# A change to a kernel

A Trainium2 kernel in raw Bass. Each change is traced through the code before it is run; then its result is given, and at the end why.

## The inputs

From the reference program:

~~~python
D_MODEL = 1024
BATCH = 1
SEQ = 128
DEPTH = 2
DEC_BATCH = 1
DEC_SEQ = 1024
PAST_LEN = 256
GRID_W = 64
HG_HEADS = 4
HG_DK = 64
HG_DV = 64
HG_QK = HG_HEADS * HG_DK
HG_W = HG_HEADS * HG_DV
DA_HEADS = 4
DA_DQK = 64
DA_DV = 2 * DA_DQK
DA_QK = 2 * DA_HEADS * DA_DQK
DA_W = DA_HEADS * DA_DV
HY_W = D_MODEL - HG_W - DA_W
HY_ORDER = 2
HY_SHORT = 3
HY_POS_EMB = 33
HY_HIDDEN = 64
HY_SHORT_DECAY_PCT = 0.3
HY_LONG_DECAY_PCT = 1.5
HY_TARGET = 1e-2
N_EXPERTS = 16
EC_CAPACITY_FACTOR = 2
D_FF_EXPERT = 1024
N_MOD = 6
CHUNK = 32
Q_BLOCK = 128
ROPE_BASE = 10000.0
NORM_EPS = 1e-6
IN_SIZES = (HG_QK, HG_QK, HG_QK, HG_W, HG_W, DA_QK, DA_QK, DA_W, (HY_ORDER + 1) * HY_W)
D_IN = 3 * HG_QK + 2 * HG_W + 2 * DA_QK + DA_W + (HY_ORDER + 1) * HY_W
kernel_name = 'hybrid_diffusion_step'
F32 = jnp.float32
~~~

The reference program's inputs, by name, type and shape:

~~~text
x_prompt: float32 [1, 128, 1024]
x_sample: float32 [1, 1024, 1024]
c: float32 [1, 1024]
cache_diff_k: float32 [1, 2, 4, 2, 256, 64]
cache_diff_v: float32 [1, 2, 4, 256, 128]
state_hgrn: float32 [1, 2, 2, 4, 64, 64]
c_ctx: float32 [1024]
norm_g: float32 [2, 2, 1024]
final_norm_g: float32 [1024]
w_mod: float32 [2, 1024, 6144]
b_mod: float32 [2, 6144]
w_in: float32 [2, 1024, 3584]
w_out: float32 [2, 1024, 1024]
hgrn_lb_logits: float32 [2, 2, 256]
hgrn_norm_g: float32 [2, 64]
diff_lambda: float32 [2, 4, 64]
diff_subln_g: float32 [2, 128]
hy_conv_w: float32 [2, 3, 768]
hy_conv_b: float32 [2, 768]
hy_filt_w1: float32 [2, 33, 64]
hy_filt_b1: float32 [2, 64]
hy_filt_w2: float32 [2, 64, 64]
hy_filt_b2: float32 [2, 64]
hy_filt_w3: float32 [2, 64, 1024]
hy_filt_freq: float32 [2, 2, 64]
hy_skip: float32 [2, 2, 256]
w_router: float32 [2, 1024, 16]
w_gate: float32 [2, 16, 1024, 1024]
w_up: float32 [2, 16, 1024, 1024]
w_down: float32 [2, 16, 1024, 1024]
~~~

## The kernel

This version passes the check below. Parts that the changes do not touch are left out, as marked.

~~~python
import math
from contextlib import ExitStack, contextmanager
import numpy as np
import concourse.bass as bass
from concourse import mybir
F32 = mybir.dt.float32
U32 = mybir.dt.uint32
I32 = mybir.dt.int32
ALU = mybir.AluOpType
ACT = mybir.ActivationFunctionType
AX = mybir.AxisListType
P = 128
D = 1024
KD = D // P
LAT, CTX = 1024, 128
TOK = LAT + CTX
NT = TOK // P
LT = LAT // P
DEPTH = 2
PAST = 256
D_IN = 3584
NMOD = 6
# ... lines 23 to 25 left out
HYW = 256
HID = 64
POS = 33
E = 16
# ... lines 30 to 34 left out
LEVELS = [64, 32, 16, 8, 4, 2, 1]
TC = 384
LAM_INIT = [0.8 - 0.6 * math.exp(-0.3 * l) for l in range(DEPTH)]
class Count:
    def __init__(self, sem):
        self.sem, self.n = sem, 0
    def done(self, ins):
        self.n += 1
        ins.then_inc(self.sem, 1)
        return self.n
    def then_wait(self, engine, ins):
        self.done(ins)
        engine.wait_ge(self.sem, self.n)
@contextmanager
def stage(nc, m, *names):
    with ExitStack() as ctx:
        sems = {n: ctx.enter_context(nc.semaphore(n)) for n in names if n[:3] != "sw_"}
        sems.update({n: m.sw_sems[n] for n in names if n[:3] == "sw_"})
        with nc.Block() as block:
            yield block, sems
        soft = [n for n in names if n[:3] == "sw_"]
        if soft:
            nc.gpsimd.dma_reset()
            nc.all_engine_barrier()
        for s in sems.values():
            nc.sync.sem_clear(s)
        nc.all_engine_barrier()
# ... lines 62 to 76 left out
def project_and_recur(nc, m, l):
# ... lines 78 to 117 left out
    with stage(nc, m, *HG_NAMES, *PR_NAMES, *AT_NAMES) as (block, s):
# ... lines 119 to 202 left out
        def _(pe):
# ... lines 204 to 220 left out
            def turn_keys(i):
# ... lines 222 to 224 left out
                src = (m.E if i < 2 else m.X)[:, i % 2]
# ... lines 226 to 472 left out
        def _(dve):
# ... lines 474 to 572 left out
            def place(n):
# ... lines 574 to 583 left out
                half = (1 if d == 0 else 0) if lev < len(LEVELS) else lev - len(LEVELS)
# ... lines 585 to 643 left out
def attention(nc, m, l):
# ... lines 645 to 664 left out
    with stage(nc, m, "spectra_loaded", "z_loaded", "early_scores", "late_scores", "step", "peak", "early_probs", "late_probs", "ratio", "combined",
# ... lines 666 to 679 left out
        def _(pe):
            def score(cols, banks, qt, h, done):
# ... lines 682 to 686 left out
                last.then_inc(s[done], 1)
# ... lines 688 to 699 left out
            def turn(n, r):
# ... lines 701 to 711 left out
                last.then_inc(s["turned"], 1)
# ... lines 713 to 743 left out
        def _(dve):
            c = Count(s["ratio"])
            st = Count(s["step"])
            def maxima(n):
# ... lines 748 to 756 left out
                st.then_wait(dve, nc.vector.tensor_reduce(m.part[:, n % 2, 1, :], banks_late[:, :, :], AX.X, ALU.max,
# ... lines 758 to 760 left out
            def combine(n):
# ... lines 762 to 768 left out
                c.then_wait(dve, nc.vector.reciprocal(m.rsum[:, n, :], m.sums[:, n, 0, :]))
# ... lines 770 to 779 left out
        def _(act):
            def probs(n, late):
                if n >= (n_late if late else NJ):
                    return
                if not late:
                    act.wait_ge(s["peak"], n + 1)
                    if n >= 2:
                        act.wait_ge(s["turned"], first_round[n - 1])
# ... lines 788 to 794 left out
            def take(n, r):
# ... lines 796 to 798 left out
                act.wait_ge(s["turned"], first_round[n] + r + 1)
# ... lines 800 to 817 left out
MAGIC = 12582912.0
TWO_PI_HI = 6.28125
TWO_PI_LO = 2 * math.pi - 6.28125
PI_BELOW = 3.1415925
# ... lines 822 to 837 stand in the diff
    return "act" if kind == "lat" and ft % 2 else "dve"
def takes_done(o):
    return sum(taker(i) == taker(o) for i in range(o + 1))
def modulate_filter_norm(nc, m, l):
    NBUF, PC = 3, 512
    HB = NMOD * D // PC
    G = KD // 4
    HT = TOK // 2
# ... lines 846 to 857 stand in the diff
        def wait_taken(engine, o):
# ... lines 859 to 876 stand in the diff
            def load_units(slot, units):
                for i, u in enumerate(units):
                    sp.dma_start(m.funits[:, slot + i], m.d["dft_units"][u]).then_inc(s[f"unit{slot + i}"], 16)
            def load_x(t):
                if t < 3:
                    sp.wait_ge(s["taps_done"], 2 * len(TAP_PAIRS))
# ... lines 883 to 897 stand in the diff
            load_w(5)
# ... lines 899 to 902 left out
            sp.wait_ge(s["spectrum"], SPECTRA.index(("lat", 1, 3)) + 1)
# ... lines 904 to 907 left out
            for i in range(2):
                sp.dma_start(m.gate_dram[:, i * PC:(i + 1) * PC], m.gate_rows[32 * i:32 * i + 2, :])\
                    .then_inc(s["stored"], 16)
            load_w(10)
            sp.wait_ge(s["spectrum"], SPECTRA.index(("lat", 0, 3)) + 1)
# ... lines 913 to 917 left out
            for i, (n, edges) in enumerate(((1, 2), (0, 2), (3, 3), (2, 4))):
                if i == 3:
                    sp.wait_ge(s["transposed"], 2 * NT)
# ... lines 921 to 951 stand in the diff
                    if b - 1 not in GATE_BLOCKS:
                        turn(b - 1)
                    else:
                        pe.wait_ge(s["rows_kept"], b)
                pe.wait_ge(s[f"w_loaded{b % NBUF}"], 16 * (b // NBUF + 1))
                for k in range(G):
                    for j in range(4):
                        last = nc.tensor.matmul(m.ps[32 * j:32 * (j + 1), 3072:3584], m.cond32[:, j * G + k, :],
                                                m.wmod[:, b % NBUF, j * G + k, :], start=(k == 0), stop=(k == G - 1))
                last.then_inc(s["w_used"], 1)
            def hidden(layer):
# ... lines 963 to 970 left out
                last.then_inc(s["hidden"], 1)
            def taps(p):
                for dd in range(2):
                    w = m.hy_w3p[:, dd * 512:(dd + 1) * 512]
                    if p:
                        pe.wait_ge(s["taps"], 2 * p - 1 + dd)
# ... lines 977 to 981 left out
                    else:
                        for half, t in enumerate(TAP_PAIRS[p]):
                            r, c0 = slice(half * HID, (half + 1) * HID), t * P - half * HT
                            at = dd * 1024 + half * 512
# ... lines 986 to 1001 stand in the diff
                    pe.wait_ge(s["h_ready"], t)
                    pe.wait_ge(s["h_ready_act"], t)
                for k in range(KD):
                    last = nc.tensor.transpose(m.ps[:, 2048 + k * P:2048 + (k + 1) * P],
                                               m.xbuf3[:, t % 3, k * P:(k + 1) * P], m.ident[:, :])
# ... lines 1007 to 1024 stand in the diff
                else:
                    wait_taken(pe, o - 4)
                bank = slice((o % 4) * 512, (o % 4 + 1) * 512)
                if kind == "gate":
                    pe.wait_ge(s["rows_kept"], GATE_BLOCKS[-1] + 1)
# ... lines 1030 to 1035 stand in the diff
                        pe.wait_ge(s["table"], 32)
                    last = nc.tensor.matmul(m.ps[:, bank], m.ctx_table[:, n, :], m.fu[:, n, LT, :], start=True, stop=True)
# ... lines 1038 to 1042 left out
                else:
# ... lines 1044 to 1048 left out
                    for jt in range(4):
                        last = nc.tensor.matmul(m.ps[:, bank], m.funits[:, slot + jt // 2, jt % 2, ft * P:(ft + 1) * P],
# ... lines 1051 to 1057 stand in the diff
                act.wait_ge(s["w_used"], b + 1)
                if b - 2 in GATE_BLOCKS:
                    act.wait_ge(s["spectrum"], GATE + 1)
                elif b >= 2:
                    act.wait_ge(s["turned"], TURNED[b - 2])
                nc.scalar.activation(m.mod_rows[:, b % 2, :], m.ps[:, 3072:3584], ACT.Copy)\
                    .then_inc(s["rows_kept"], 1)
            def absolute(t):
# ... lines 1066 to 1073 stand in the diff
                    act.wait_ge(s[f"x_loaded{t % 3}"], 16 * (a + 1))
                    if t:
                        act.wait_ge(s["squared"], t)
# ... lines 1077 to 1079 left out
                nc.scalar.activation(m.rt[:, 3 * a:3 * a + 3], m.ms[:, 3 * a:3 * a + 3], ACT.Sqrt)\
                    .then_inc(s["root"], 1)
# ... lines 1082 to 1088 stand in the diff
                                                ACT.Identity, bias=m.mod[:, k, g:g + 1],
                                                scale=m.mod[:, KD + k, g:g + 1])
                last.then_inc(s["h_ready_act"], 1)
            act.wait_ge(s["biased"], 1)
            for layer in range(2):
                act.wait_ge(s["hidden"], layer + 1)
                nc.scalar.activation(m.hy_a[:, :], m.ps[:, 0:HT], ACT.Identity, bias=m.hy_bf[:, layer:layer + 1],
# ... lines 1096 to 1105 stand in the diff
                    act.wait_ge(s["spectrum"], o + 1)
                    nc.scalar.activation(m.spec[n][:, ft, :], m.ps[:, (o % 4) * 512:(o % 4 + 1) * 512], ACT.Copy)\
# ... lines 1108 to 1117 left out
        @block.vector
        def _(dve):
# ... lines 1120 to 1135 stand in the diff
                nc.vector.tensor_scalar(a, a, PI_BELOW, -PI_BELOW, ALU.min, ALU.max).then_inc(s["reduced"], 1)
            dve.wait_ge(s["decay_loaded"], 16)
            for p, pair in enumerate(TAP_PAIRS):
                a0, step, n = pair[0], pair[-1] - pair[0] or 1, len(pair)
                for dd in range(2):
                    dve.wait_ge(s["taps_done"], 2 * p + dd + 1)
                    tiles = slice(a0, pair[-1] + 1, step)
                    nc.vector.tensor_tensor(
# ... lines 1144 to 1153 stand in the diff
                dve.wait_ge(s["taps"], 2 * len(TAP_PAIRS))
                f, u = m.fu[0:1, 0, 0:NT:LT], m.fu[0:1, 1, 0:NT:LT]
# ... lines 1156 to 1170 stand in the diff
                nc.vector.tensor_scalar(m.ms[:, r], m.ss[:, r], 1.0 / D, EPS, ALU.mult, ALU.add).then_inc(s["mean"], 1)
                dve.wait_ge(s["root"], a + 1)
                nc.vector.reciprocal(m.rs[:, r], m.rt[:, r]).then_inc(s["inverse"], 1)
                dve.wait_ge(s["inverse"], a + 1)
                for t in range(3 * a, 3 * a + 3):
                    nc.vector.tensor_scalar(m.xbuf3[:, t % 3], m.xbuf3[:, t % 3], m.rs[:, t:t + 1], None, ALU.mult)\
                        .then_inc(s["row_normed"], 1)
# ... lines 1178 to 1189 stand in the diff
                bank = slice((o % 4) * 512, (o % 4 + 1) * 512)
                if kind == "gate":
                    dve.wait_ge(s["gate_bias"], 16)
                    for i in range(2):
                        r = slice(32 * i, 32 * i + 2)
                        last = nc.vector.tensor_tensor(m.gate_rows[r, :], m.ps[r, bank], m.gate_bias[r, :], ALU.add)
# ... lines 1196 to 1201 stand in the diff
                else:
                    out = m.spec[n][:, ft, :] if kind == "lat" else m.f_ctx[:, n, :]
                    nc.vector.tensor_copy(out, m.ps[:, bank]).then_inc(s["taken_dve"], 1)
            def edges(o):
                kind, n, ft = SPECTRA[o]
                if (kind, n) == ("ctx", 1):
                    dve.wait_ge(s["taken_dve"], takes_done(o))
# ... lines 1209 to 1213 left out
                dve.wait_ge(s["taken_dve"], takes_done(o))
                row = m.spec[n][0:1, 0, :]
                if n == 1:
                    for i in (1, 2):
                        c.done(nc.vector.tensor_copy(m.f_mid[:, i, :], m.spec[1][:, 0, :]))
                    dve.wait_ge(s["step"], c.n)
                    nc.vector.tensor_scalar(row, row, 0.5, None, ALU.mult).then_inc(s["edge"], 1)
                elif n == 0:
                    c.then_wait(dve, nc.vector.tensor_copy(m.f_mid[:, 0, :], m.spec[0][:, 0, :]))
                    nc.vector.tensor_scalar(row, row, 0.5, None, ALU.mult).then_inc(s["edge"], 1)
                elif n == 3:
                    for i, sign in ((1, 0.5), (2, -0.5)):
                        c.done(nc.vector.tensor_scalar(m.f_mid[0:1, i, :], row, sign, None, ALU.mult))
                    dve.wait_ge(s["step"], c.n)
# ... lines 1228 to 1230 left out
            for o in range(len(SPECTRA)):
                if o == SPECTRA.index(("lat", 0, 0)):
                    dve.wait_ge(s["absolute"], 6)
                if o == SPECTRA.index(("lat", 3, 0)):
                    dve.wait_ge(s["absolute"], NT)
# ... lines 1236 to 1238 left out
                if o == 0:
# ... lines 1240 to 1249 stand in the diff
                    rows(ROWS_AT[o])
# ... lines 1251 to 1274 stand in the diff
    half = LT // 2
    return x[:, 0:LAT].rearrange("p (j n two) -> p two j n", two=2, n=P)[:, t // half, t % half]
def conv_weights(m, j, both=False):
# ... lines 1278 to 1282 left out
def mix_and_norm(nc, m, l):
# ... lines 1284 to 1298 left out
    with stage(nc, m, *(f"unit{u}" for u in range(8)), *(f"inv{u}" for u in range(8)), *(f"z{j}" for j in range(3, 6)),
# ... lines 1300 to 1307 left out
        def _(sp):
# ... lines 1309 to 1316 left out
            for n, src in enumerate(("dft_cos_ctx", "dft_sin_ctx", "dft_sin_t_ctx")):
                sp.dma_start(m.ctab[:, n, :], m.d[src]).then_inc(s["ctx_loaded"], 16)
# ... lines 1319 to 1328 left out
            for h in range(2):
                sp.dma_start(m.wo[:, :, h * 512:(h + 1) * 512], w[h]).then_inc(s[f"w_loaded{h}"], 16)
# ... lines 1331 to 1333 left out
            for t in range(NT + 2):
                if t < NT:
# ... lines 1336 to 1338 left out
                    if t >= 3:
                        sp.wait_ge(s[f"stored{t % 3}"], 16 * (t // 3))
# ... lines 1341 to 1349 left out
        def _(pe):
# ... lines 1351 to 1409 left out
            def turn(ct):
# ... lines 1411 to 1414 left out
                last.then_inc(s["turned"], 1)
# ... lines 1416 to 1456 left out
            def turn_x(t):
# ... lines 1458 to 1515 left out
        def _(act):
# ... lines 1517 to 1563 left out
            def keep(q):
                act.wait_ge(s["routed"], q + 1)
                nc.scalar.activation(m.by_expert[:, q * TC:(q + 1) * TC], m.ps[:, 3072:3072 + TC], ACT.Copy)\
                    .then_inc(s["routed_kept"], 1)
# ... lines 1568 to 1631 left out
                def add(out, x, op):
                    dve.wait_ge(s["product"], p.n)
                    p.then_wait(dve, nc.vector.tensor_tensor(out, out, x, op))
# ... lines 1635 to 1739 left out
def route_and_experts(nc, m, l):
# ... lines 1741 to 1744 left out
    with stage(nc, m, "centred", "exps", "aff", "turned", "aff_t", "found", "cast", "rev_loaded", "sel_turned", "sel_kept",
# ... lines 1746 to 1783 left out
        def _(pe):
# ... lines 1785 to 1827 left out
            for e in range(E):
# ... lines 1829 to 1876 left out
                pe.sem_inc(s["w_down1_used"], 1)
# ... lines 1878 to 1895 left out
        def _(act):
            act.wait_ge(s["centred"], 1)
            nc.scalar.activation(m.aff[:, :, :], m.aff[:, :, :], ACT.Exp).then_inc(s["exps"], 1)
            act.wait_ge(s["turned"], 1)
# ... lines 1900 to 1926 left out
        def _(dve):
# ... lines 1928 to 1931 left out
            c.then_wait(dve, nc.vector.tensor_reduce(sm, lg, AX.X, ALU.max))
# ... lines 1933 to 1935 left out
            c.then_wait(dve, nc.vector.tensor_reduce(sm, m.aff[:, :, :], AX.X, ALU.add))
            c.then_wait(dve, nc.vector.reciprocal(sm, sm))
            half = LT // 2
# ... lines 1939 to 2017 left out
def epilogue(nc, m):
    with stage(nc, m, *(f"x_loaded{t}" for t in range(NT)), "g_loaded", "squared", "mean", "root", "inverse", "gained",
# ... lines 2020 to 2023 left out
        def _(sp):
# ... lines 2025 to 2027 left out
            for t in range(NT):
                sp.wait_ge(s["gained"], t + 1)
                sp.dma_start(m.o["x"][t * P:(t + 1) * P, :], m.er_x[:, t]).then_inc(s["stored"], 16)
            sp.wait_ge(s["stored"], 16 * NT)
# ... lines 2032 to 2042 left out
        def _(dve):
            for a in range(NT // G):
# ... lines 2045 to 2049 left out
                nc.vector.reciprocal(m.rs[:, r], m.rt[:, r]).then_inc(s["inverse"], 1)
# ... lines 2051 to 2054 left out
                    nc.vector.scalar_tensor_tensor(m.er_x[:, t], m.er_x[:, t], m.rs[:, t:t + 1], gain,
                                                   ALU.mult, ALU.mult).then_inc(s["gained"], 1)
# ... lines 2057 to 2062 stand in the diff
    m.d = d
    m.o = outs
    with ExitStack() as ctx:
        def sb(name, shape, dt=F32):
            return ctx.enter_context(nc.sbuf_tensor(name, shape, dt))
        m.ps = ctx.enter_context(nc.psum_tensor("ps", [P, 8 * 512], F32))
        m.ident = sb("ident", [P, P])
        m.ones = sb("ones", [P, P])
# ... lines 2071 to 2078 stand in the diff
        m.dec = sb("dec", [P, 4, NT])
        m.lb = sb("lb", [P, 36])
# ... lines 2081 to 2084 left out
        def view(at, *dims):
            n = int(np.prod(dims))
            assert at + n <= ARENA, (at, dims)
            a = arena[:, at:at + n]
            names = "abcd"[:len(dims)]
            if len(dims) == 1:
                return a
            return a.rearrange(f"p ({' '.join(names)}) -> p {' '.join(names)}", **dict(zip(names, dims)))
        m.view = view
# ... lines 2094 to 2103 left out
        m.X = view(36388, 2, TOK)
# ... lines 2105 to 2112 left out
        m.hsq, m.gate = view(22528, NT, 256), view(24832, NT, 256)
# ... lines 2114 to 2140 left out
        m.c_yr = view(50468, HYW)
        m.alt = sb("alt_sb", [P, 1])
# ... lines 2143 to 2153 stand in the diff
        m.xn = view(15360, 3, D)
# ... lines 2155 to 2180 left out
        m.wbuf = view(24576, 6, KD, 512)
# ... lines 2182 to 2189 stand in the diff
        m.f_rest, m.f_mid = view(27904, 6 * 512), view(27904, 3, 512)
        m.f_ctx, m.f_nyq = view(29440, 2, 512), view(30464, 512)
        m.funits = view(30976, 4, 2, LAT // 2)
        m.mag = view(35072, 2, 2, 512)
# ... lines 2194 to 2200 stand in the diff
        m.x_in = lambda l: m.x_dram if l else d["x"]
        m.gate_dram = nc.dram_tensor("mix_gate", (2, D), F32, kind="Internal").ap()
# ... lines 2203 to 2205 left out
        m.sw_sems = {n: ctx.enter_context(nc.semaphore(n)) for n in
# ... lines 2207 to 2215 left out
def prologue(nc, m):
    with stage(nc, m, "loaded") as (block, s):
        @block.sync
        def _(sp):
            sp.dma_start(m.cond[:, :, :], m.d["cond"]).then_inc(s["loaded"], 16)
            sp.dma_start(m.row_number[:, :], m.d["row_number"]).then_inc(s["loaded"], 16)
            sp.dma_start(m.ident[:, :], m.d["ident"]).then_inc(s["loaded"], 16)
            sp.dma_start(m.select[:, :], m.d["select"]).then_inc(s["loaded"], 16)
            sp.dma_start(m.alt[:, :], m.d["alt"]).then_inc(s["loaded"], 16)
# ... lines 2225 to 2233 left out
def host_arrays(i):
    f = np.float32
    a = {}
    a["x"] = np.concatenate([i["x_sample"][0], i["x_prompt"][0]], axis=0)
# ... lines 2238 to 2249 stand in the diff
    a["layer_const"] = np.array([[min(l, 1), (min(l, 1) - 1) * 1e30, LAM_INIT[l], 1 - LAM_INIT[l]]
# ... lines 2251 to 2270 left out
    a["cache_k"] = i["cache_diff_k"][0]
# ... lines 2272 to 2282 stand in the diff
    lo, hi = math.log(1e-2) / 1.5, math.log(1e-2) / 0.3
    deltas = np.linspace(lo, hi, HYW, dtype=f)
    pos_parts, decay_parts = [], []
    for name, length in (("lat", LAT), ("ctx", CTX)):
# ... lines 2287 to 2325 left out
def kernel(**inputs):
# ... lines 2327 to 2330 left out
    ins = {n: nc.dram_tensor("in_" + n, a.shape, mybir.dt.from_np(a.dtype), kind="ExternalInput").ap()
# ... lines 2332 to 2337 left out
~~~

## The check

Each version is built for the chip and then run in the instruction-level simulator with its race detector on. The run must end, and the outputs must be finite and agree with the reference within bounds. A version can fail by a data race, a semaphore race, a deadlock, NaN or inf, wrong values, a read of memory that it has not written, or a refusal by the build. The simulator fills memory that was never written with NaN and refuses most reads of bytes that still belong to an earlier tile.

## Change 1, to the kernel above

~~~diff
--- before.py
+++ after.py
@@ -822,16 +822,15 @@
 def filter_outputs():
     def lat(n):
         return [("lat", n, ft) for ft in range(LT // 2)]
-    return lat(1) + [("ctx", 0, 0), ("ctx", 1, 0), ("alt", 1, 0), ("gate", 0, 0)] + lat(0) + [("alt", 0, 0)] + lat(3) + lat(2)
+    return lat(1) + [("ctx", 0, 0), ("ctx", 1, 0), ("alt", 1, 0), ("gate", 0, 0)] + lat(0) + [("alt", 0, 0), ("sum", 0, 0)] + lat(3) + lat(2)
 SPECTRA = filter_outputs()
 TAP_PAIRS = ((4,), (0, 5), (1, 6), (2, 7), (3, 8))
 MAG_ORDER = [0, 8, 4, 5, 6, 7, 1, 2, 3]
-AFTER = {0: [("mod", 4)], 2: [("sum", 0), ("sum", 8), ("mod", 5)], 3: [("x", 0)], 4: [("x", 1), ("sum", 4), ("sum", 5)],
-         5: [("x", 2)], 6: [("sum", 6), ("sum", 7)], 7: [("mod", 6)], 8: [("sum", 1), ("sum", 2)], 9: [("mod", 7)],
-         10: [("x", 3), ("sum", 3)], 11: [("x", 4), ("mod", 8)], 12: [("x", 5)], 13: [("mod", 9)],
+AFTER = {0: [("mod", 3)], 1: [("mod", 4)], 3: [("mod", 5), ("x", 0)], 5: [("x", 1)], 6: [("x", 2)], 7: [("mod", 6)],
+         9: [("mod", 7)], 10: [("x", 3)], 11: [("x", 4), ("mod", 8)], 13: [("x", 5), ("mod", 9)],
          15: [("x", 6), ("mod", 10)], 16: [("x", 7)], 17: [("x", 8), ("mod", 11)], 19: [("turn", 11)]}
-ABS_AT = {3: (4, 5), 5: (6, 7), 7: (1, 2), 9: (3,)}
-SQUARES_AT = {0: 0, 7: 1, 13: 2}
+ABS_AT = {0: (4,), 1: (5,), 2: (6,), 3: (7,), 4: (1,), 6: (2,), 8: (3,)}
+SQUARES_AT = {1: 0, 7: 1, 13: 2}
 ROWS_AT = {2: 0, 8: 1, 14: 2}
 def taker(o):
     kind, n, ft = SPECTRA[o]
@@ -846,12 +845,10 @@
     GATE_BLOCKS = (4, 5)
     GATE = SPECTRA.index(("gate", 0, 0))
     TURNED = {b: i + 1 for i, b in enumerate(x for x in range(HB) if x not in GATE_BLOCKS)}
-    SUM0 = 3584 + 2 * NMOD * KD
     fold, unfold = m.fu[:, 0], m.fu[:, 1]
-    small = 5 + 3
-    with stage(nc, m, *(f"w_loaded{b}" for b in range(NBUF)), "w_used", "rows_kept", "turned", "mod_read", "step",
-               "cond_ready", "mod_small", "conv_loaded", "small_loaded", "decay_loaded", "w3_folded", "biased", "hidden",
-               "argued", "reduced", "sine", "taps_done", "taps", "absolute", "magnitude", "summed", "edge_rows",
+    with stage(nc, m, *(f"w_loaded{b}" for b in range(NBUF)), "w_used", "rows_kept", "turned", "mod_kept", "mod_shaped", "step",
+               "cond_ready", "mod_small", "small_loaded", "pos_loaded", "decay_loaded", "w3_folded", "biased", "hidden",
+               "argued", "reduced", "sine", "taps_done", "taps", "absolute", "magnitude", "added", "edge_rows",
                "evens_summed", "table", "unit0", "unit1", "unit2", "unit3", "spectrum", "taken_dve", "taken_act", "edge",
                "gate_bias", "gate_rows", "stored", "x_loaded0", "x_loaded1", "x_loaded2", "squared", "mean", "root",
                "inverse", "row_normed", "transposed", "h_ready", "h_ready_act", "next_w") as (block, s):
@@ -859,18 +856,13 @@
             engine.wait_ge(s[f"taken_{taker(o)}"], takes_done(o))
         @block.sync
         def _(sp):
-            for dst, src in ((m.hy_pos[0:POS, :], m.d["pos_all"]), (m.hy_w1[0:POS, :], m.d["hy_w1"][l]),
-                             (m.hy_w2[0:HID, :], m.d["hy_w2"][l]), (m.hy_w2[HID:P, :], m.d["hy_w2"][l]),
-                             (m.hy_w3[0:HID, :], m.d["hy_w3"][l]), (m.hy_w3[HID:P, :], m.d["hy_w3"][l]),
-                             (m.hy_bf[0:HID, :], m.d["hy_bf"][l]), (m.hy_bf[HID:P, :], m.d["hy_bf"][l])):
-                sp.dma_start(dst, src).then_inc(s["small_loaded"], 16)
+            sp.dma_start(m.hy_pos[0:POS, :], m.d["pos_all"]).then_inc(s["pos_loaded"], 16)
+            sp.dma_start(m.hy_small[:, :], m.d["hy_small"][l]).then_inc(s["small_loaded"], 16)
             w = m.d["w_mod"][l].rearrange("(k p) (b n) -> b p k n", p=P, n=PC)
             sp.dma_start(m.wmod[:, 0], w[0]).then_inc(s["w_loaded0"], 16)
-            sp.dma_start(m.b_mod[:, :], m.d["b_mod"][l]).then_inc(s["mod_small"], 16)
-            sp.dma_start(m.norm_g[:, :], m.d["norm_g"][l]).then_inc(s["mod_small"], 16)
+            sp.dma_start(m.decay[:, :, :], m.d["decay_all"]).then_inc(s["decay_loaded"], 16)
             sp.dma_start(m.wmod[:, 1], w[1]).then_inc(s["w_loaded1"], 16)
-            sp.dma_start(m.decay[:, :, :], m.d["decay_all"]).then_inc(s["decay_loaded"], 16)
-            sp.dma_start(m.wmod[:, 2], w[2]).then_inc(s["w_loaded2"], 16)
+            sp.dma_start(m.layer_small[:, :], m.d["layer_small"][l]).then_inc(s["mod_small"], 16)
             def load_w(b):
                 sp.wait_ge(s["w_used"], b - NBUF + 1)
                 sp.dma_start(m.wmod[:, b % NBUF], w[b]).then_inc(s[f"w_loaded{b % NBUF}"], 16)
@@ -883,15 +875,14 @@
                 else:
                     sp.wait_ge(s["transposed"], 2 * (t - 2))
                 sp.dma_start(m.xbuf3[:, t % 3], m.x_in(l)[t * P:(t + 1) * P, :]).then_inc(s[f"x_loaded{t % 3}"], 16)
+            load_units(0, (2, 3))
+            sp.dma_start(m.wmod[:, 2], w[2]).then_inc(s["w_loaded2"], 16)
             load_w(3)
-            load_units(0, (2, 3))
             load_w(4)
             for t in range(3):
                 load_x(t)
             sp.wait_ge(s["w3_folded"], 2)
             sp.dma_start(m.gate_bias[:, :], m.d["gate_bias"][l]).then_inc(s["gate_bias"], 16)
-            for dst, src in ((m.hy_cw, "hy_conv_w"), (m.hy_cb, "hy_conv_b"), (m.hy_skip, "hy_skip")):
-                sp.dma_start(dst[:, :], m.d[src][l]).then_inc(s["conv_loaded"], 16)
             sp.dma_start(m.ctx_table[:, 0, :], m.d["dft_cos_ctx"]).then_inc(s["table"], 16)
             sp.dma_start(m.ctx_table[:, 1, :], m.d["dft_sin_ctx"]).then_inc(s["table"], 16)
             load_units(2, (0, 1))
@@ -921,31 +912,44 @@
                     for b in range(2):
                         sp.dma_start(m.Wr[:, b], w_in_block(m, l, b)).then_inc(s["next_w"], 16)
                 sp.wait_ge(s["edge"], edges)
-                for ft in (2, 3):
-                    wait_taken(sp, SPECTRA.index(("lat", n, ft)))
-                sp.dma_start(f[:, n * 2048:(n + 1) * 2048], m.spec[n].rearrange("p f c -> p (f c)"))\
-                    .then_inc(s["stored"], 16)
+                for fts in ((0, 1, 2, 3),) if i < 3 else ((0, 1, 2), (3,)):
+                    for ft in fts[-2:]:
+                        wait_taken(sp, SPECTRA.index(("lat", n, ft)))
+                    sp.dma_start(f[:, n * 2048 + fts[0] * 512:n * 2048 + (fts[-1] + 1) * 512],
+                                 m.spec[n][:, fts[0]:fts[-1] + 1, :].rearrange("p f c -> p (f c)"))\
+                        .then_inc(s["stored"], 16)
                 if i == 2:
                     sp.dma_start(f[:, 4 * 2048:], m.f_rest).then_inc(s["stored"], 16)
-            sp.wait_ge(s["stored"], 16 * 7)
+            sp.wait_ge(s["stored"], 16 * 8)
             sp.wait_ge(s["next_w"], 32)
         @block.gpsimd
         def _(pool):
+            def add(i):
+                pool.wait_ge(s["magnitude"], i + 1)
+                first = m.mag[:, 0, 0] if i == 2 else m.mag_sum
+                if i > 2:
+                    pool.wait_ge(s["added"], i - 2)
+                nc.gpsimd.tensor_tensor(m.mag_sum, first, m.mag[:, i % 2 if i > 2 else 1, 0], ALU.add)\
+                    .then_inc(s["added"], 1)
+            add(2)
+            add(3)
             pool.wait_ge(s["edge_rows"], 1)
             for i, (a, b) in enumerate(((fold[:, 0], fold[:, 1]), (m.f_even, fold[:, 2]), (m.f_even, fold[:, 3]))):
                 if i:
                     pool.wait_ge(s["evens_summed"], i)
                 nc.gpsimd.tensor_tensor(m.f_even, a, b, ALU.add).then_inc(s["evens_summed"], 1)
+                add(4 + i)
+            add(7)
+            add(8)
         @block.tensor
         def _(pe):
             def turn(b):
                 pe.wait_ge(s["rows_kept"], b + 1)
-                if b == GATE_BLOCKS[-1] + 1:
-                    pe.wait_ge(s["mod_read"], 1)
+                if b:
+                    pe.wait_ge(s["mod_kept"], TURNED[b] - 1)
                 for q in range(PC // P):
-                    at = 3584 + (b * (PC // P) + q) * 2
-                    last = nc.tensor.matmul(m.ps[:, at:at + 2], m.mod_rows[:, b % 2, q * P:(q + 1) * P], m.select[:, :],
-                                            start=True, stop=True)
+                    last = nc.tensor.transpose(m.ps[:, 3584 + q * P:3584 + (q + 1) * P],
+                                               m.mod_rows[:, b % 2, q * P:(q + 1) * P], m.ident[:, :])
                 last.then_inc(s["turned"], 1)
             def modulate(b):
                 if b >= 1:
@@ -986,16 +990,6 @@
                             last = nc.tensor.matmul(m.ps[:, at:at + 512], m.hy_h[r, c0:c0 + P], w[r], start=True,
                                                     stop=True)
                     last.then_inc(s["taps_done"], 1)
-            def column_sums(t):
-                i = MAG_ORDER.index(t)
-                pe.wait_ge(s["magnitude"], i + 1)
-                if i == 0:
-                    pe.wait_ge(s["mod_read"], 1)
-                for n in range(4):
-                    at = SUM0 + 4 * t + n
-                    last = nc.tensor.matmul(m.ps[:, at:at + 1], m.mag[:, i % 2, 0, n * P:(n + 1) * P], m.ones[:, 0:1],
-                                            start=True, stop=True)
-                last.then_inc(s["summed"], 1)
             def turn_x(t):
                 pe.wait_ge(s["row_normed"], t + 1)
                 if t:
@@ -1007,18 +1001,18 @@
                     if k in (3, 7):
                         last.then_inc(s["transposed"], 1)
             pe.wait_ge(s["cond_ready"], 1)
-            pe.wait_ge(s["small_loaded"], 16 * small)
+            pe.wait_ge(s["pos_loaded"], 16)
+            pe.wait_ge(s["small_loaded"], 16)
             hidden(0)
-            modulate(0)
             pe.wait_ge(s["sine"], 1)
             hidden(1)
-            modulate(1)
+            modulate(0)
             pe.wait_ge(s["sine"], 2)
             pe.wait_ge(s["w3_folded"], 2)
             for p in range(len(TAP_PAIRS)):
                 taps(p)
                 if p in (1, 3):
-                    modulate(2 + p // 2)
+                    modulate(1 + p // 2)
             for o, (kind, n, ft) in enumerate(SPECTRA):
                 if o < 4:
                     pe.wait_ge(s["taps"], 2 * len(TAP_PAIRS))
@@ -1030,6 +1024,13 @@
                     for i, b in enumerate(GATE_BLOCKS):
                         last = nc.tensor.matmul(m.ps[32 * i:32 * i + E, bank], m.select_e[:, :], m.mod_rows[:, b % 2, :],
                                                 start=True, stop=True)
+                elif kind == "sum":
+                    pe.wait_ge(s["added"], LT - 1)
+                    for g, mag in enumerate((m.mag_sum, m.mag_ctx)):
+                        for n in range(4):
+                            at = bank.start + 4 * g + n
+                            last = nc.tensor.matmul(m.ps[:, at:at + 1], mag[:, n * P:(n + 1) * P], m.ones[:, 0:1],
+                                                    start=True, stop=True)
                 elif kind == "ctx":
                     if n == 0:
                         pe.wait_ge(s["edge_rows"], 1)
@@ -1051,7 +1052,7 @@
                                                 m.fu[:, part, 4 * par + jt, :], start=(jt == 0), stop=(jt == 3))
                 last.then_inc(s["spectrum"], 1)
                 for what, i in AFTER.get(o, ()):
-                    {"mod": modulate, "sum": column_sums, "x": turn_x, "turn": turn}[what](i)
+                    {"mod": modulate, "x": turn_x, "turn": turn}[what](i)
         @block.scalar
         def _(act):
             def keep(b):
@@ -1066,8 +1067,12 @@
                 i = MAG_ORDER.index(t)
                 p = [t in pair for pair in TAP_PAIRS].index(True)
                 act.wait_ge(s["taps"], 2 * p + 2)
-                if i >= 2:
-                    act.wait_ge(s["summed"], i - 1)
+                if i == 3:
+                    act.wait_ge(s["added"], 1)
+                elif i == 2:
+                    act.wait_ge(s["magnitude"], 2)
+                elif i > 3:
+                    act.wait_ge(s["added"], i - 3)
                 nc.scalar.activation(m.mag[:, i % 2], m.fu[:, :, t, :], ACT.Abs).then_inc(s["absolute"], 1)
             def squares(a):
                 for t in range(3 * a, 3 * a + 3):
@@ -1082,7 +1087,7 @@
             def shape_h(t):
                 g = 0 if t < LT else 1
                 if t == 0:
-                    act.wait_ge(s["mod_read"], 2)
+                    act.wait_ge(s["mod_shaped"], 1)
                 act.wait_ge(s["transposed"], 2 * t + 1)
                 for k in range(4):
                     last = nc.scalar.activation(m.hT[:, k, t * P:(t + 1) * P], m.ps[:, 2048 + k * P:2048 + (k + 1) * P],
@@ -1096,10 +1101,10 @@
                                      scale=m.hy_bf[:, 2 + layer:3 + layer]).then_inc(s["argued"], 1)
                 act.wait_ge(s["reduced"], layer + 1)
                 nc.scalar.activation(m.hy_h[:, :], m.hy_a[:, :], ACT.Sin).then_inc(s["sine"], 1)
-                keep(layer)
+            keep(0)
+            keep(1)
+            absolute(0)
             keep(2)
-            absolute(0)
-            keep(3)
             absolute(8)
             for o, (kind, n, ft) in enumerate(SPECTRA):
                 if taker(o) == "act":
@@ -1120,16 +1125,30 @@
             c = Count(s["step"])
             c.then_wait(dve, nc.vector.memset(m.cond32[:, :, :], 0.0))
             nc.vector.tensor_copy(m.cond32[:, :, 0:2], m.cond[:, :, :]).then_inc(s["cond_ready"], 1)
-            dve.wait_ge(s["small_loaded"], 16 * small)
+            dve.wait_ge(s["small_loaded"], 16)
             nc.vector.tensor_tensor(m.hy_bf[:, 0:2], m.hy_bf[:, 0:2], m.hy_bf[:, 2:4], ALU.mult).then_inc(s["biased"], 1)
             for dd, op in enumerate((ALU.add, ALU.subtract)):
                 nc.vector.tensor_tensor(m.hy_w3p[:, dd * 512:(dd + 1) * 512], m.hy_w3[:, 0:512], m.hy_w3[:, 512:1024], op)\
                     .then_inc(s["w3_folded"], 1)
+            def modulation(b):
+                dve.wait_ge(s["turned"], TURNED[b])
+                turned = m.ps[:, 3584:4096].rearrange("p (q j r) -> p q r j", q=PC // P, j=4)
+                nc.vector.tensor_reduce(m.mod[:, 4 * b:4 * b + 4, :], turned[:, :, 0:2, :], AX.X, ALU.add)\
+                    .then_inc(s["mod_kept"], 1)
+            def finish_modulation(j0, j1, norm):
+                if norm == 0:
+                    dve.wait_ge(s["mod_small"], 16)
+                dve.wait_ge(s["mod_kept"], TURNED[j1 // 4 - 1])
+                c.then_wait(dve, nc.vector.tensor_tensor(m.mod[:, j0:j1, :], m.mod[:, j0:j1, :],
+                                                         m.b_mod[:, j0:j1].unsqueeze(2).to_broadcast([P, j1 - j0, 2]),
+                                                         ALU.add))
+                sc = m.mod[:, (3 * norm + 1) * KD:(3 * norm + 2) * KD, :]
+                g = m.norm_g[:, norm * KD:(norm + 1) * KD].unsqueeze(2).to_broadcast([P, KD, 2])
+                nc.vector.scalar_tensor_tensor(sc, sc, 1.0, g, ALU.add, ALU.mult).then_inc(s["mod_shaped"], 1)
             a, k = m.hy_a[:, :], m.hy_k[:, :]
             for layer in range(2):
                 dve.wait_ge(s["argued"], layer + 1)
-                c.then_wait(dve, nc.vector.tensor_scalar(k, a, 1.0 / (2 * math.pi), None, ALU.mult))
-                c.then_wait(dve, nc.vector.tensor_scalar(k, k, MAGIC, None, ALU.add))
+                c.then_wait(dve, nc.vector.tensor_scalar(k, a, 1.0 / (2 * math.pi), MAGIC, ALU.mult, ALU.add))
                 c.then_wait(dve, nc.vector.tensor_scalar(k, k, MAGIC, None, ALU.subtract))
                 c.then_wait(dve, nc.vector.scalar_tensor_tensor(a, k, -TWO_PI_HI, a, ALU.mult, ALU.add))
                 c.then_wait(dve, nc.vector.scalar_tensor_tensor(a, k, -TWO_PI_LO, a, ALU.mult, ALU.add))
@@ -1144,10 +1163,14 @@
                         m.fu[:, dd, tiles].rearrange("p t (o c) -> p t o c", c=HYW),
                         m.ps[:, dd * 1024:dd * 1024 + n * 512].rearrange("p (t o c) -> p t o c", t=n, c=HYW),
                         m.decay[:, tiles, :].unsqueeze(2).to_broadcast([P, n, 2, HYW]), ALU.mult).then_inc(s["taps"], 1)
+                if p == 2:
+                    modulation(0)
+            modulation(1)
             def magnitude(t):
                 i = MAG_ORDER.index(t)
                 dve.wait_ge(s["absolute"], i + 1)
-                nc.vector.tensor_tensor(m.mag[:, i % 2, 0], m.mag[:, i % 2, 0], m.mag[:, i % 2, 1], ALU.max)\
+                out = m.mag_ctx if t == LT else m.mag[:, i % 2, 0]
+                nc.vector.tensor_tensor(out, m.mag[:, i % 2, 0], m.mag[:, i % 2, 1], ALU.max)\
                     .then_inc(s["magnitude"], 1)
             def edge_rows():
                 dve.wait_ge(s["absolute"], 2)
@@ -1156,15 +1179,6 @@
                 c.then_wait(dve, nc.vector.tensor_scalar(f, f, 0.5, None, ALU.mult))
                 c.then_wait(dve, nc.vector.scalar_tensor_tensor(f, u, 0.5, f, ALU.mult, ALU.add))
                 nc.vector.tensor_copy(u, f).then_inc(s["edge_rows"], 1)
-            def modulation(j0, j1, norm):
-                nc.vector.tensor_tensor(m.mod[:, j0:j1, :],
-                                        m.ps[:, 3584 + 2 * j0:3584 + 2 * j1].rearrange("p (j g) -> p j g", g=2),
-                                        m.b_mod[:, j0:j1].unsqueeze(2).to_broadcast([P, j1 - j0, 2]), ALU.add)\
-                    .then_inc(s["mod_read"], 1)
-                dve.wait_ge(s["mod_read"], 2 * norm + 1)
-                sc = m.mod[:, (3 * norm + 1) * KD:(3 * norm + 2) * KD, :]
-                g = m.norm_g[:, norm * KD:(norm + 1) * KD].unsqueeze(2).to_broadcast([P, KD, 2])
-                nc.vector.scalar_tensor_tensor(sc, sc, 1.0, g, ALU.add, ALU.mult).then_inc(s["mod_read"], 1)
             def rows(a):
                 r = slice(3 * a, 3 * a + 3)
                 dve.wait_ge(s["squared"], 3 * a + 3)
@@ -1178,12 +1192,19 @@
             def shape_h(t):
                 g = 0 if t < LT else 1
                 if t == 0:
-                    dve.wait_ge(s["mod_read"], 2)
+                    dve.wait_ge(s["mod_shaped"], 1)
                 dve.wait_ge(s["transposed"], 2 * t + 2)
                 for k in range(4, 8):
                     last = nc.vector.tensor_scalar(m.hT[:, k, t * P:(t + 1) * P], m.ps[:, 2048 + k * P:2048 + (k + 1) * P],
                                                    m.mod[:, KD + k, g:g + 1], m.mod[:, k, g:g + 1], ALU.mult, ALU.add)
                 last.then_inc(s["h_ready"], 1)
+            def scale_conv_weights():
+                total, rn = m.hy_sum, m.hy_rn
+                c.then_wait(dve, nc.vector.reciprocal(rn, total))
+                nc.vector.tensor_tensor(m.hy_cw2, m.hy_cw[:, 0:12].rearrange("p (j k) -> p j k", k=3).unsqueeze(1)
+                                        .to_broadcast([P, 2, 4, 3]), rn.unsqueeze(3).to_broadcast([P, 2, 4, 3]), ALU.mult)
+                nc.vector.tensor_tensor(m.hy_cb2, m.hy_cb[:, 0:4].unsqueeze(1).to_broadcast([P, 2, 4]), rn, ALU.mult)
+                nc.vector.tensor_tensor(m.hy_skip2, m.hy_skip.unsqueeze(1).to_broadcast([P, 2, 4]), total, ALU.mult)
             def take(o):
                 kind, n, ft = SPECTRA[o]
                 dve.wait_ge(s["spectrum"], o + 1)
@@ -1196,6 +1217,13 @@
                         last.then_inc(s["gate_rows"], 1)
                     dve.wait_ge(s["gate_rows"], 2)
                     dve.sem_inc(s["taken_dve"], 1)
+                elif kind == "sum":
+                    for g, length in enumerate((LAT // 2, CTX)):
+                        at = bank.start + 4 * g
+                        c.done(nc.vector.tensor_scalar(m.hy_sum[:, g, :], m.ps[:, at:at + 4], float(length), None, ALU.mult))
+                    dve.wait_ge(s["step"], c.n)
+                    dve.sem_inc(s["taken_dve"], 1)
+                    scale_conv_weights()
                 elif kind == "alt":
                     out = m.f_mid[0:1, 0, :] if n == 0 else m.f_nyq[0:1, :]
                     nc.vector.tensor_scalar(out, m.ps[0:1, bank], 0.5, None, ALU.mult).then_inc(s["taken_dve"], 1)
@@ -1240,10 +1268,6 @@
                     magnitude(0)
                     magnitude(8)
                     edge_rows()
-                if o == 1:
-                    dve.wait_ge(s["mod_small"], 32)
-                    dve.wait_ge(s["turned"], TURNED[3])
-                    modulation(0, 2 * KD, 0)
                 for t in ABS_AT.get(o, ()):
                     magnitude(t)
                 if o in ROWS_AT:
@@ -1251,24 +1275,13 @@
                 for what, i in AFTER.get(o, ()):
                     if what == "x":
                         shape_h(i)
-            dve.wait_ge(s["summed"], NT)
-            dve.wait_ge(s["turned"], TURNED[HB - 1])
-            modulation(3 * KD, NMOD * KD, 1)
-            total, rn = m.hy_sum[:, :, :], m.hy_rn[:, :, :]
-            c.done(nc.vector.tensor_reduce(m.hy_sum[:, 0, :], m.ps[:, SUM0:SUM0 + 4 * LT].rearrange("p (t n) -> p n t", n=4),
-                                           AX.X, ALU.add))
-            c.done(nc.vector.tensor_scalar(m.hy_sum[:, 1, :], m.ps[:, SUM0 + 4 * LT:SUM0 + 4 * NT], float(CTX), None,
-                                           ALU.mult))
-            dve.wait_ge(s["step"], c.n)
-            c.then_wait(dve, nc.vector.tensor_scalar(m.hy_sum[:, 0, :], m.hy_sum[:, 0, :], float(LAT // 2), None, ALU.mult))
-            c.then_wait(dve, nc.vector.reciprocal(rn, total))
-            dve.wait_ge(s["conv_loaded"], 48)
-            nc.vector.tensor_tensor(m.hy_cw2[:, :, :, :],
-                                    m.hy_cw[:, 0:12].rearrange("p (j k) -> p j k", k=3).unsqueeze(1).to_broadcast([P, 2, 4, 3]),
-                                    rn.unsqueeze(3).to_broadcast([P, 2, 4, 3]), ALU.mult)
-            nc.vector.tensor_tensor(m.hy_cb2[:, :, :], m.hy_cb[:, 0:4].unsqueeze(1).to_broadcast([P, 2, 4]), rn, ALU.mult)
-            nc.vector.tensor_tensor(m.hy_skip2[:, :, :], m.hy_skip[:, :].unsqueeze(1).to_broadcast([P, 2, 4]), total,
-                                    ALU.mult)
+                    elif what == "mod" and i - 1 not in GATE_BLOCKS:
+                        modulation(i - 1)
+                        if i == 4:
+                            finish_modulation(0, 2 * KD, 0)
+                    elif what == "turn":
+                        modulation(i)
+                        finish_modulation(3 * KD, NMOD * KD, 1)
 def token_tile(x, t):
     if t == LT:
         return x[:, LAT:TOK]
@@ -2057,6 +2070,8 @@
 class Mem:
     pass
 ARENA = 52400
+HY_SMALL = 1216
+LAYER_SMALL = 28 + NMOD * KD + 2 * KD
 SPEC = (4 * LT // 2 + 3 + 3) * 512
 def build(nc, d, outs):
     m = Mem()
@@ -2071,8 +2086,6 @@
         m.cond = sb("cond", [P, KD, 2])
         m.select = sb("select_sb", [P, 2])
         m.mod = sb("mod", [P, NMOD * KD, 2])
-        m.b_mod = sb("b_mod_sb", [P, NMOD * KD])
-        m.norm_g = sb("norm_g_sb", [P, 2 * KD])
         rows = sb("row_stats", [P, 4, NT])
         m.ss, m.ms, m.rt, m.rs = (rows[:, i] for i in range(4))
         m.small = sb("small", [P, NT * HEADS])
@@ -2143,11 +2156,13 @@
         m.select_e = sb("select_e_sb", [P, E])
         m.row_number = sb("row_number_sb", [P, 1])
         m.sub_gain = sb("sub_gain", [P, 1])
-        conv = sb("conv_weights", [P, 84])
-        m.hy_cw, m.hy_cb, m.hy_skip = conv[:, 0:18], conv[:, 18:24], conv[:, 24:28]
-        m.hy_sum, m.hy_rn, m.hy_cb2, m.hy_skip2 = (conv[:, 28 + 8 * i:36 + 8 * i].rearrange("p (g n) -> p g n", g=2)
+        conv = sb("layer_weights", [P, 84 + LAYER_SMALL - 28])
+        m.layer_small = conv[:, 84 - 28:]
+        m.hy_cw, m.hy_cb, m.hy_skip = conv[:, 56:74], conv[:, 74:80], conv[:, 80:84]
+        m.b_mod, m.norm_g = conv[:, 84:84 + NMOD * KD], conv[:, 84 + NMOD * KD:]
+        m.hy_sum, m.hy_rn, m.hy_cb2, m.hy_skip2 = (conv[:, 8 * i:8 * i + 8].rearrange("p (g n) -> p g n", g=2)
                                                    for i in range(4))
-        m.hy_cw2 = conv[:, 60:84].rearrange("p (g j k) -> p g j k", g=2, k=3)
+        m.hy_cw2 = conv[:, 32:56].rearrange("p (g j k) -> p g j k", g=2, k=3)
         m.wo = view(38656, KD, D)
         m.xr = view(25088, 3, D)
         m.dx = view(28160, 2, D)
@@ -2182,8 +2197,10 @@
         m.xbuf3, m.xsq = view(9216, 3, D), view(12288, D)
         m.hy_pos, m.hy_h = view(9216, TOK), view(10368, TOK // 2)
         m.hy_a, m.hy_k = view(10944, TOK // 2), view(11520, TOK // 2)
-        m.hy_w3p, m.hy_w1, m.hy_w2, m.hy_bf = view(12096, 1024), view(13120, HID), view(13184, HID), view(13248, 4)
-        m.hy_w3, m.decay = view(13312, 1024), view(14336, NT, HYW)
+        m.hy_w3p, m.hy_small = view(12096, 1024), view(13120, HY_SMALL)
+        m.hy_w1, m.hy_w2, m.hy_bf, m.hy_w3 = view(13120, HID), view(13184, HID), view(13248, 4), view(13312, 1024)
+        m.decay = view(14336, NT, HYW)
+        m.mag_sum, m.mag_ctx, m.f_even = view(14336, 512), view(14848, 512), view(15360, 512)
         m.gate_bias, m.gate_rows = view(13312, 512), view(13824, 512)
         m.fu = view(16640, 2, NT, 512)
         m.spec = [view(at, LT // 2, 512) for at in (16640 + 4 * 512, 25856, 16640 + 13 * 512, 16640)]
@@ -2194,7 +2211,6 @@
         m.mod_rows = view(37120, 2, 512)
         m.cond32 = view(38144, KD, 32)
         m.ctx_table = view(38400, 2, CTX)
-        m.f_even = view(38656, 512)
         m.wmod = view(39168, 3, KD, 512)
         m.av_dram = nc.dram_tensor("av_rows", (TOK, HEADS * DV), F32, kind="Internal").ap()
         m.x_dram = nc.dram_tensor("x_rows", (TOK, D), F32, kind="Internal").ap()
@@ -2238,12 +2254,10 @@
     a["cond"] = np.ascontiguousarray(np.stack([i["c"][0], i["c_ctx"]], axis=-1).reshape(KD, P, 2).transpose(1, 0, 2))
     a["select"] = np.tile(np.eye(32, 2, dtype=f), (4, 1))
     a["w_mod"] = i["w_mod"]
-    a["b_mod"] = np.ascontiguousarray(i["b_mod"].reshape(DEPTH, NMOD * KD, P).transpose(0, 2, 1))
     a["gate_bias"] = np.zeros((DEPTH, P, 512), f)
     for half in range(2):
         for g in range(2):
             a["gate_bias"][:, 32 * half + g] = i["b_mod"][:, 2 * D + half * 512:2 * D + (half + 1) * 512]
-    a["norm_g"] = np.ascontiguousarray(i["norm_g"].reshape(DEPTH, 2 * KD, P).transpose(0, 2, 1))
     a["w_in"] = i["w_in"]
     a["ident"] = np.eye(P, dtype=f)
     a["lb_logits"] = np.ascontiguousarray(i["hgrn_lb_logits"].reshape(DEPTH * 4, P).T)
@@ -2272,11 +2286,20 @@
     a["cache_v"] = i["cache_diff_v"][0]
     a["diff_lambda"] = i["diff_lambda"].reshape(DEPTH, 4 * DQ)
     a["diff_subln_col"] = np.ascontiguousarray(i["diff_subln_g"][:, :, None])
-    a["hy_w1"], a["hy_w2"], a["hy_w3"] = i["hy_filt_w1"], i["hy_filt_w2"], i["hy_filt_w3"]
-    a["hy_bf"] = np.stack([i["hy_filt_b1"], i["hy_filt_b2"], i["hy_filt_freq"][:, 0], i["hy_filt_freq"][:, 1]], axis=-1)
-    a["hy_conv_w"] = np.ascontiguousarray(i["hy_conv_w"].reshape(DEPTH, 3, 6, P).transpose(0, 3, 2, 1).reshape(DEPTH, P, 18))
-    a["hy_conv_b"] = np.ascontiguousarray(i["hy_conv_b"].reshape(DEPTH, 6, P).transpose(0, 2, 1))
-    a["hy_skip"] = np.ascontiguousarray(i["hy_skip"].reshape(DEPTH, 4, P).transpose(0, 2, 1))
+    small = np.zeros((DEPTH, P, HY_SMALL), f)
+    small[:, 0:POS, 0:HID] = i["hy_filt_w1"]
+    for half in range(2):
+        r = slice(half * HID, (half + 1) * HID)
+        small[:, r, HID:2 * HID] = i["hy_filt_w2"]
+        for j, n in enumerate((i["hy_filt_b1"], i["hy_filt_b2"], i["hy_filt_freq"][:, 0], i["hy_filt_freq"][:, 1])):
+            small[:, r, 128 + j] = n
+        small[:, r, 192:] = i["hy_filt_w3"]
+    a["hy_small"] = small
+    by_channel = [i["hy_conv_w"].reshape(DEPTH, 3, 6, P).transpose(0, 3, 2, 1).reshape(DEPTH, P, 18),
+                  i["hy_conv_b"].reshape(DEPTH, 6, P).transpose(0, 2, 1), i["hy_skip"].reshape(DEPTH, 4, P).transpose(0, 2, 1),
+                  i["b_mod"].reshape(DEPTH, NMOD * KD, P).transpose(0, 2, 1),
+                  i["norm_g"].reshape(DEPTH, 2 * KD, P).transpose(0, 2, 1)]
+    a["layer_small"] = np.ascontiguousarray(np.concatenate(by_channel, axis=2))
     a["reverse"] = np.ascontiguousarray(np.eye(P, dtype=f)[::-1])
     a["row_number"] = np.arange(P, dtype=f)[:, None]
     a["alt"] = np.where(np.arange(P) % 2, -1, 1).astype(f)[:, None]
~~~

### Trace

1. The diff, in order.
- Schedule tables: SPECTRA gains ("sum",0,0); AFTER, ABS_AT and SQUARES_AT are rewritten; MAG_ORDER stays.
- Semaphores: `mod_kept`, `mod_shaped`, `pos_loaded` and `added` replace `mod_read`, `summed` and `conv_loaded`.
- Sync: packed `hy_small` and `layer_small` loads, wmod 2 later, the last spectrum stored in two parts, `stored` target 8.
- Pool: `add(i)` into `mag_sum`. PE: `turn` becomes four transposes in bank 7; column sums become one spectrum entry.
- ACT: new `absolute` waits and keep order. DVE: `modulation`, `finish_modulation`, a fused MAGIC step, `magnitude` with `mag_ctx`, `scale_conv_weights`.
- Layout: `mag_sum`, `mag_ctx` and `f_even` lie over `decay`; the weights are packed. Host arrays are packed to match.

2. Spectrum indices: lat1 0-3, ctx 4-5, alt1 6, gate 7, lat0 8-11, alt0 12, sum 13, lat3 14-17, lat2 18-21. Banks are o % 4, so sum uses bank 1, after `wait_taken(pe, 9)`. DVE reads eight columns there, waits on `step`, then raises `taken_dve`. Entry 17 waits for that take. This closes.

3. Modulation chain. PE runs modulate 0 after hidden(1), 1 after taps(1), 2 after taps(3), then 3, 4, 5, 6, 7, 8, 9, 10, 11 after o = 0, 1, 3, 7, 9, 11, 13, 15, 17, and turn(11) after 19. TURNED is 1-4 for blocks 0-3 and 5-10 for blocks 6-11. turn(1) waits for mod_kept 1, from modulation(0), which DVE runs after the p == 2 tap multiply; that waits for turned 1, issued after taps(1). There is no cycle. turn(2) needs mod_kept 2, from modulation(1), after the last tap multiply, which PE has already fed. turn(11) needs mod_kept 9, from modulation(10) at o = 17. Each overwrite of bank 7 follows its read.

4. Do the transposes give the right numbers? Column q*128 + 32*j + r holds output q, partial j, group r. `p (q j r) -> p q r j` with r = 32, cut to 0:2 and reduced over j, gives [P,4,2], which matches `m.mod[:, 4b:4b+4, :]`. finish_modulation(0,16) waits for count 4, and (24,48) waits for 10. Blocks 4 and 5 are the gate. The values hold.

5. Weight loads: w2 has no wait, w3 needs w_used 1 and w4 needs w_used 2. The x loads need taps_done 10, which depends on modulate(2) and w2, both ahead of them. ACT keep(4) waits for turned 3, given in modulate(3) at o = 0. No deadlock shows.

6. Layout over decay (14336-16639). mag_ctx is written by magnitude(8) after absolute 2; absolute(8) waited for taps 10, so every decay read has ended. mag_sum waits for magnitude 3, and f_even for edge_rows. f_even's old place is simply free. Their last readers, sum at 13 and any f_even reader of the spectra, precede the `transposed` 18 that guards the next stage's prefetch, since PE reaches x 8 only after o = 17. The packed offsets 0, 64, 128, 192 match 13120, 13184, 13248, 13312, and zeros fill the gaps. LAYER_SMALL is 92: 18 + 6 + 4 + 48 + 16. The conv tile grows by 64 while b_mod and norm_g leave 64. Total unchanged.

7. Stored count: two gate stores, three whole spectra, two parts and f_rest make 8, which agrees with `16 * 8`.

8. Magnitude accumulation, by slots. `i = MAG_ORDER.index(t)` with [0, 8, 4, 5, 6, 7, 1, 2, 3]. `absolute` writes `m.mag[:, i % 2]`.
- t=0, i=0: slot 0; magnitude(0) leaves the maximum in mag[:,0,0].
- t=8, i=1: slot 1; magnitude(8) writes mag_ctx, leaving |fu[:,0,8]| in mag[:,1,0].
- t=4, i=2: `elif i == 2: act.wait_ge(s["magnitude"], 2)`, then slot 2 % 2 = 0.

9. Is tile 0's maximum consumed before that third write? The only consumer is add(2), which waits for magnitude 3, and magnitude 3 is raised by magnitude(4), which needs absolute 3. So absolute(4) must overwrite slot 0 before add(2) can run.

10. What does add(2) compute? `first = m.mag[:, 0, 0] if i == 2`, and the second operand is slot 1 (`i % 2 if i > 2 else 1`). Slot 0 holds tile 4's maximum. Slot 1 holds part 0 of the absolute context tile 8, because absolute(5), i=3, waits for added 1. The result is tile 4 plus |fold of context|. Tile 0 is missing. The operands look written for tile 4 in slot 1, but both `absolute` and `magnitude` use i % 2.

11. Later trips: add(3) reads slot 1 (tile 5); add(4) slot 0 (tile 6) after magnitude 5; add(8) slot 0 (tile 3). absolute i=4 waits for added 1, so slot 0 was read; i=5 waits for 2, i=8 for 5. Seven adds give added 7, as PE waits for. Everything is ordered and written, so neither a race nor NaN comes from this; pool's dependence on edge_rows closes as DVE raises it at o = 0.

12. Size of the error: the latent sum becomes hy_sum[:,0,:], whose reciprocal scales the conv weights and bias, with the total scaling the skip. Decay rates run from ln(0.01)/1.5 = -3.07 to ln(0.01)/0.3 = -15.4. Taking the decay as exponential over a unit-length axis, tile 0 holds the even positions of the first quarter: it carries somewhat over a quarter of the sum for the slow channels and about half of it for the fast ones. The context tile spans the whole decay and lacks the other part, so it is much smaller. The latent normaliser drops by about a fifth up to about two fifths, in both layers.

13. Weighing: waits, banks, counts and layouts close. The slot mix-up is certain on every schedule and leaves finite numbers. The forecast is wrong values in the latent filter normalisation; the only doubt is whether the bounds notice it.

Verdict before the run: it gives wrong values (chance of passing: 5 in 100).

### Result

The version deadlocked.

~~~text
DeadlockException: Deadlock detected!
simulate(): machine quiescent with 13 timeline(s) still parked — deadlock:
  Core 0: DVE waits for ACT, ACT waits for DVE.
  Core 0: DVE is stuck at I-882 (TensorTensor, kernel.py:1173): absolute (Sem126) is 4 and must be >= 5. ACT I-678 (Activation, kernel.py:1076) would add 1, but comes 4 instructions after I-672, where ACT is stuck; 4 more instructions would add to it.
  Core 0: ACT is stuck at I-672 (Activation, kernel.py:1085): mean (Sem147) is 0 and must be >= 1. DVE I-884 (TensorScalarPtr, kernel.py:1185) would add 1, but comes 1 instruction after I-882, where DVE is stuck; 2 more instructions would add to it.
  Core 0: PL is stuck at I-189 (EventSemaphore, just before kernel.py:932): magnitude 
~~~

## Trying a fix

DVE waits for `absolute` 5, in `magnitude(6)` (index 4 of `MAG_ORDER`), which the new `ABS_AT` puts at o = 2 ahead of `rows(0)`. ACT's `absolute` is 4: tiles 0, 8, 4, 5. It stands in `squares(0)`, now at o = 1, waiting for `mean` 1, which only `rows(0)` gives. Its `absolute(6)` likely comes at o = 2, behind that. `squares(1)` at 7 and `magnitude(3)` before `rows(1)` at 8 form the same cycle. A repair must raise `mean` before the later magnitude; running `rows` first on DVE cures both and keeps the tables. Hidden behind it is the slot fault of steps 9 and 10: the waits and `add(2)` intend index 2 in slot 1, so `absolute` and `magnitude` must both use it.

~~~diff
--- before.py
+++ after.py
@@ -1074,5 +1074,6 @@
                 elif i > 3:
                     act.wait_ge(s["added"], i - 3)
-                nc.scalar.activation(m.mag[:, i % 2], m.fu[:, :, t, :], ACT.Abs).then_inc(s["absolute"], 1)
+                slot = 1 if i == 2 else i % 2
+                nc.scalar.activation(m.mag[:, slot], m.fu[:, :, t, :], ACT.Abs).then_inc(s["absolute"], 1)
             def squares(a):
                 for t in range(3 * a, 3 * a + 3):
@@ -1170,6 +1171,7 @@
                 i = MAG_ORDER.index(t)
                 dve.wait_ge(s["absolute"], i + 1)
-                out = m.mag_ctx if t == LT else m.mag[:, i % 2, 0]
-                nc.vector.tensor_tensor(out, m.mag[:, i % 2, 0], m.mag[:, i % 2, 1], ALU.max)\
+                slot = 1 if i == 2 else i % 2
+                out = m.mag_ctx if t == LT else m.mag[:, slot, 0]
+                nc.vector.tensor_tensor(out, m.mag[:, slot, 0], m.mag[:, slot, 1], ALU.max)\
                     .then_inc(s["magnitude"], 1)
             def edge_rows():
@@ -1269,8 +1271,8 @@
                     magnitude(8)
                     edge_rows()
+                if o in ROWS_AT:
+                    rows(ROWS_AT[o])
                 for t in ABS_AT.get(o, ()):
                     magnitude(t)
-                if o in ROWS_AT:
-                    rows(ROWS_AT[o])
                 for what, i in AFTER.get(o, ()):
                     if what == "x":
~~~

`rows(0)` and `rows(1)` now need only the squares that ACT issued before its stop, so ACT goes on to the next `absolute`. Index 2 writes slot 1 after `magnitude` 2, index 3 reuses it after `added` 1, and slot 0 keeps tile 0 until `add(2)`. Counts and space stay the same. The remaining risk is in left-out lines: the order of the x loads around `squares(2)` at 13, and how `edges` treats the new entry. Chance of passing: 77 in 100.

The patched version passed the check.

The pass confirms the cycle's cure; no hunk ran alone, and the patched version was not run on a chip. The magnitudes at entries 2 and 8 now follow `rows`. "need only the squares" is false: `rows` also executes `dve.wait_ge(s["root"], a + 1)`. "must raise `mean`" is too strong: `squares` after the later `absolute` would do. The place of `absolute(6)`, the x loads and `edges` were guesses at left-out lines.

## Why change 1 failed

Each queue keeps program order, so a wait closes a cycle when the increment that it needs stands behind another engine's wait on it. The old tables put no magnitude at entry 2 or 8, which protected the order magnitudes before `rows`. The rule comes from the code's order and the message. The Trainium skill's page on debugging hangs names unsatisfiable semaphore waits as a cause of hangs, so a chip would hang too.

The trace in hindsight. Step 3 used the new `AFTER`, but no step set the new `ABS_AT` and `SQUARES_AT` against DVE's printed loop over the magnitudes, followed by `if o in ROWS_AT`. Step 5 said "No deadlock shows" after following the weight loads, the x loads and ACT's `keep(4)`. Step 11 said "Everything is ordered and written", and step 13 said the waits close. Neither walked `squares` and `rows`. Writing ACT's entries 1 and 2 beside DVE's entry 2 would have shown the cycle. ACT's loop over the entries is left out, so its calls there have to be read from the two tables.

Steps 8 to 10 found a separate slot fault, and the code bears it out. The deadlock came first, so the wrong values were never seen in a run. The patched version mends it by sending index 2 to slot 1 in both `absolute` and `magnitude`, which agrees with the slots that `add` reads.

To carry over. When a change moves work between entries of per-engine schedule tables, write both engines' calls in order around every entry where they wait on each other, including calls that the diff leaves in place. Here that means above all `squares`, `absolute`, `magnitude` and `rows` at entries 1-2 and 7-8.
